# A change to a kernel

A Trainium2 kernel in raw Bass. Each change is traced through the code before it is run; then its result is given, and at the end why.

## The inputs

From the reference program:

~~~python
D_MODEL = 1024
BATCH = 1
SEQ = 256
DEPTH = 1
HEAD_DIM = 64
N_HEADS = D_MODEL // HEAD_DIM
MOBA_HEADS = N_HEADS // 2
DIL_HEADS = N_HEADS - MOBA_HEADS
MOBA_WIDTH = MOBA_HEADS * HEAD_DIM
DIL_WIDTH = DIL_HEADS * HEAD_DIM
MIX_WIDTH = MOBA_WIDTH + DIL_WIDTH
IN_WIDTH = 3 * MIX_WIDTH
MOBA_BLOCK = 256
MOBA_TOPK = 3
MOBA_Q_CHUNK = 32
DIL_PAIRS = ((128, 1), (512, 4), (2048, 16))
DIL_BLOCK = 128
REL_BUCKETS = 32
REL_MAX_EXACT = 16
REL_MAX_DIST = 2048
PEER_HEADS = 8
PEER_N_KEYS = 128
PEER_N_EXPERTS = PEER_N_KEYS * PEER_N_KEYS
PEER_TOPK = 16
PEER_DK = 128
PEER_CHUNK = 128
DEEPNORM_ALPHA = (2 * DEPTH) ** 0.25
DEEPNORM_BETA = (8 * DEPTH) ** -0.25
LN_EPS = 1e-5
NEG_INF = -1e30
kernel_name = "hybrid_moba_dilated_peer_block"
_drawn_inputs = setup_inputs
def setup_inputs(seed: int = 0) -> dict:
    key = jax.random.key(seed)
    ks = jax.random.split(key, 17)
    f32 = jnp.float32
    def nrm(k, shape, s):
        return jax.random.normal(k, shape, f32) * s
    beta = DEEPNORM_BETA
    col_scale = jnp.concatenate([
        jnp.ones((2 * MOBA_WIDTH,), f32), jnp.full((MOBA_WIDTH,), beta, f32),
        jnp.ones((2 * DIL_WIDTH,), f32), jnp.full((DIL_WIDTH,), beta, f32)])
    return {
        "x": nrm(ks[0], (BATCH, SEQ, D_MODEL), 1.0),
        "c": nrm(ks[1], (BATCH, D_MODEL), 1.0),
        "w_ada": nrm(ks[2], (DEPTH, D_MODEL, 6 * D_MODEL), 0.2 * D_MODEL ** -0.5),
        "b_ada": nrm(ks[3], (DEPTH, 6 * D_MODEL), 0.01),
        "w_in": nrm(ks[4], (DEPTH, D_MODEL, IN_WIDTH), D_MODEL ** -0.5) * col_scale,
        "rel_bias": nrm(ks[5], (N_HEADS, REL_BUCKETS), 0.2),
        "gn_moba": 1.0 + nrm(ks[6], (DEPTH, MOBA_WIDTH), 0.02),
        "gn_dil": 1.0 + nrm(ks[7], (DEPTH, DIL_WIDTH), 0.02),
        "w_out": nrm(ks[8], (DEPTH, MIX_WIDTH, D_MODEL), beta * MIX_WIDTH ** -0.5),
        "ln1_g": 1.0 + nrm(ks[9], (DEPTH, D_MODEL), 0.02),
        "ln1_b": nrm(ks[10], (DEPTH, D_MODEL), 0.02),
        "w_q_peer": nrm(ks[11], (DEPTH, D_MODEL, PEER_HEADS * PEER_DK), D_MODEL ** -0.5),
        "sub_keys": nrm(ks[12], (DEPTH, 2, PEER_N_KEYS, PEER_DK // 2), (PEER_DK // 2) ** -0.5),
        "peer_u": nrm(ks[13], (DEPTH, PEER_N_EXPERTS, D_MODEL), beta * D_MODEL ** -0.5),
        "peer_v": nrm(ks[14], (DEPTH, PEER_N_EXPERTS, D_MODEL), beta),
        "ln2_g": 1.0 + nrm(ks[15], (DEPTH, D_MODEL), 0.02),
        "ln2_b": nrm(ks[16], (DEPTH, D_MODEL), 0.02),
    }
def setup_inputs(seed=0):
    import zlib
    import numpy as np
    out = dict(_drawn_inputs(seed))
    spreads = {}
    factors = {'gn_moba': 11.416, 'gn_dil': 12.071, 'ln2_g': 8.351, 'ln2_b': 8.225}
    for name, (base, spread) in spreads.items():
        noise = np.random.default_rng([zlib.crc32(name.encode()), seed]).standard_normal(out[name].shape)
        drawn = base * np.exp(spread * noise) if base else spread * noise
        out[name] = __import__('jax').numpy.asarray(drawn.astype(out[name].dtype))
    for name, factor in factors.items():
        out[name] = (out[name] * factor).astype(out[name].dtype)
    return out
~~~

## The kernel

This version passes the check below. Parts that the changes do not touch are left out, as marked.

~~~python
import math
from contextlib import ExitStack
import numpy as np
import concourse.bass as bass
from concourse import mybir
F32 = mybir.dt.float32
I32 = mybir.dt.int32
U32 = mybir.dt.uint32
ALU = mybir.AluOpType
ACT = mybir.ActivationFunctionType
AX = mybir.AxisListType
P = 128
D = 1024
T = 256
NT = T // P
KC = D // P
HD = 64
NH = 16
CH = 512
BUCKETS = 32
ROW = 384
MASKED = -1e30
ALPHA = 2.0 ** 0.25
EPS = 1e-5
SCALE = HD ** -0.5
PH = 8
NK = 128
TOPK = 16
SLOTS = PH * TOPK
PAIR = 2 * TOPK
TURNS = SLOTS // PAIR
RING = 8
WRING = 4
TAKEN = -3e38
DIAGS = 4
PIECES = 12
EXP_PIECE = 7
STREAM = [("ada", 0), ("ada", 2), ("in", 0), ("ada", 1), ("ada", 3), ("in", 1), ("ada", 4), ("in", 2), ("in", 3), ("ada", 5),
          ("in", 4), ("ada", 6), ("ada", 7), ("ada", 8), ("ada", 9), ("in", 5), ("out", 0), ("ada", 10), ("out", 1), ("q", 0),
          ("ada", 11), ("q", 1)]
LN_PLACE, H_PLACE = 4, 5
W_PLACES = [0, 1, LN_PLACE, 2, 3, H_PLACE, 1, 0, 2, 3, LN_PLACE, H_PLACE, 1, 3, H_PLACE, 2, 1, 3, LN_PLACE, 3]
W_ROUND = [W_PLACES[:n].count(place) for n, place in enumerate(W_PLACES)]
W_ORDER = [0, 2, 1, 3, 4, 5, 6, 7, 8, 9, 10, 11]
BY_PE = {2: (3, 6, 7)}
NARROW = [4, 5, 6, 7, 0, 1]
WIDE = [2, 3] + NARROW
WIDE_FROM = 36
G1, SH2, SC2, G2 = range(4)
UNITS = [(0, 0, 0, 0), (0, 0, 1, 0), (0, 1, 0, 0), (0, 1, 1, 0), (1, 1, 0, 0), (1, 1, 0, 1), (1, 1, 1, 0), (1, 1, 1, 1),
         (1, 0, 0, 0), (1, 0, 0, 1), (1, 0, 1, 0), (1, 0, 1, 1)]
FIRST = (0, 1)
PLAN = (
    [("qkz", 0, 0), ("qkz", 0, 1), ("qkz", 1, 0), ("wsum", 0), ("bias",), ("qkz", 1, 1), ("modp", 0)] + [("modk", 2, k) for k in BY_PE[2]]
    + [("wsum", 2), ("modc", 0), ("qkh", 0, 0), ("qkh", 0, 1), ("wsum", 1), ("modp", 1),
       ("qkh", 1, 0), ("wsum", 3), ("modc", 1), ("qkh", 1, 1), ("qk", 0, 0), ("qk", 0, 1), ("qk", 1, 0), ("qk", 1, 1), ("wsum", 4),
       ("S", 0), ("S", 1), ("v", 0, 0), ("wsum", 5), ("qk", 2, 0), ("Tr", 0), ("Tr", 1), ("modrow", 0), ("madd", 0), ("PV", 0), ("PV", 1),
       ("wsum", 6), ("qk", 2, 1), ("modrow", 1), ("madd", 1), ("yT", 0, 0), ("wsum", 7), ("qk", 3, 0), ("modrow", 2), ("madd", 2), ("wsum", 8),
       ("modrow", 3), ("madd", 3), ("qk", 3, 1), ("wsum", 9), ("S", 2), ("S", 3), ("modrow", 4), ("madd", 4), ("v", 1, 0), ("wsum", 10),
       ("modrow", 5), ("madd", 5), ("Tr", 2), ("Tr", 3), ("wo", 0, 0, 0), ("wsum", 11), ("PV", 2), ("PV", 3), ("ny", 0),
       ("wo", 0, 0, 1), ("yT", 0, 1), ("modrow", 6), ("xa", 0), ("wo", 0, 1, 0), ("wo", 0, 1, 1), ("rows2",), ("madd", 6), ("ln1a", 0),
       ("v", 1, 1), ("free", 0), ("ln1b", 0), ("hT", 0, 0), ("hT", 0, 1), ("S", 4), ("q", 0, 0),
       ("s", 0, 0, 0), ("s", 0, 0, 1), ("Tr", 4), ("modrow", 7)]
    + [("piece", 0, j) for j in range(EXP_PIECE + 1)]
    + [("q", 0, 1), ("free", 1), ("s", 0, 1, 0), ("s", 0, 1, 1)]
    + [("piece", 0, j) for j in range(EXP_PIECE + 1, PIECES)]
    + [("madd", 7), ("S", 5), ("PV", 4), ("v", 0, 1), ("free", 2)]
)
HEAD1 = [(0,), (1, 2), (3,), (4, 5), (6,), (7,), (8,), (9, 10), (11,)]
LAG = 2
BY_DVE = [i for i in range(16, 112) if i % 16 in (2, 4, 5)]
FOLD = 114
BESIDE = {
    0: [("Tr", 5)], 2: [("PV", 5)],
    3: [("S", 6), ("S", 7)], 5: [("Tr", 6), ("Tr", 7)], 7: [("PV", 6), ("PV", 7)], 9: [("S", 8), ("S", 9), ("yT", 1, 1)],
    11: [("Tr", 8), ("Tr", 9)], 13: [("PV", 8), ("PV", 9)],
    15: [("S", 10), ("S", 11)], 17: [("Tr", 10), ("Tr", 11)], 19: [("PV", 10), ("PV", 11)], 20: [("ny", 1)], 21: [("yT", 1, 0)],
    22: [("wo", 1, 1, 1)], 24: [("wo", 1, 1, 0)], 25: [("xa", 1)], 26: [("wo", 1, 0, 1)], 28: [("wo", 1, 0, 0)], 29: [("free", 4), ("ln1a", 1)],
    31: [("ln1b", 1)], 32: [("q", 0, 2)], 34: [("s", 0, 2, 0)], 35: [("s", 0, 2, 1)], 37: [("hT", 1, 0)], 38: [("hT", 1, 1)],
    44: [("q", 0, 3)], 46: [("s", 0, 3, 0)], 47: [("s", 0, 3, 1)], 52: [("q", 1, 2)], 116: [("x1", 0)], 119: [("x1", 1)],
    60: [("q", 1, 3)], 68: [("q", 1, 0)], 76: [("q", 1, 1)],
} | {84 + 2 * i + z: [("s", 1, i, z)] for i in range(4) for z in range(2)} | {96 + 2 * j: [("lnb", j // 2, j % 2)] for j in range(8)}
def gather_steps(i):
    turn, s = divmod(i, TOPK)
    out = [("dot", i)]
    if i < len(HEAD1):
        out += [("piece", 1, j) for j in HEAD1[i]]
    head, j = divmod(i - TOPK // 2, TOPK)
    if head >= 0 and head + 2 < NT * PH and j < PIECES:
        out += [("piece", head + 2, j)]
    out += BESIDE.get(i, [])
    if i >= SLOTS:
        out += {SLOTS + 3: [("ln2a", 0)], SLOTS + 7: [("ln2b", 0)], SLOTS + 10: [("ln2c", 0, n) for n in range(2)]}.get(i, [])
    if i == FOLD:
        out += [("fold",)]
    return out + ([("slot", i - LAG)] if i >= LAG else [])
PLAN += [step for i in range(NT * SLOTS) for step in gather_steps(i)]
PLAN += [("slot", NT * SLOTS - LAG + i) for i in range(LAG)]
PLAN += [("ln2a", 1), ("ln2b", 1), ("ln2c", 1, 0), ("ln2c", 1, 1)]
CHUNK = {key: n for n, key in enumerate(STREAM)}
STEP_BANKS = 6
NO_FILL = ("qkz", "qkh", "modp", "modk", "ny", "xa", "rows2", "ln1a", "ln1b", "x1", "piece", "madd", "wsum", "free", "dot", "slot", "fold", "ln2a", "ln2b", "ln2c")
FILLS = [s for s in PLAN if s[0] not in NO_FILL]
LATE = [("wo", 0, 1, n) for n in range(2)]
PLACE = {s: (n % STEP_BANKS, n // STEP_BANKS) for n, s in enumerate(s for s in FILLS if s not in LATE)}
PLACE |= {s: (STEP_BANKS + n % 2, n // 2) for n, s in enumerate(LATE)}
RING_AT = [(NARROW[i % len(NARROW)] if i < WIDE_FROM else WIDE[(i - WIDE_FROM) % RING]) for i in range(NT * SLOTS)]
RING_ROUND = [RING_AT[:i].count(r) for i, r in enumerate(RING_AT)]
RING_BEFORE = [max((j for j in range(i) if RING_AT[j] == r), default=None) for i, r in enumerate(RING_AT)]
PE_SLOTS = [i for i in range(NT * SLOTS) if i not in BY_DVE]
def unit_heads(u):
    t, g, par, half = UNITS[u]
    b0, n = (0, 4) if t == 0 else (2 * half, 2)
    return b0, n, 8 * g + 4 * par + b0
class Steps:
    def __init__(self, eng, sem):
        self.eng, self.sem, self.n = eng, sem, 0
    def then(self, ins):
        ins.then_inc(self.sem, 1)
        self.n = self.n + 1
    def settle(self):
        self.eng.wait_ge(self.sem, self.n)
def build(nc, A, out):
    ctx = ExitStack()
    with ctx:
        def sb(name, shape, dt=F32):
            return ctx.enter_context(nc.sbuf_tensor(name, shape, dt))
        def sem(name):
            return ctx.enter_context(nc.semaphore(name))
        ring = sb("ring", [P, RING, 2 * D])
        wring = ring[:].rearrange("p r c -> p (r c)").rearrange("p (w k n) -> p w k n", w=WRING, k=KC)
        xT_y = sb("xT_y", [P, KC * T])
# ... lines 133 to 135 left out
        hT = hT_yT[:].rearrange("p (k t) -> p k t", k=KC)
        x = sb("x", [P, NT, D])
        QT_h2T = sb("QT_h2T", [P, KC * T])
        QT = QT_h2T[:].rearrange("p (b t) -> p b t", b=KC)
        h2T = [part.rearrange("p (k c) -> p k c", k=KC) for part in (xT_y[:, 0:D], QT_h2T[:, D:2 * D])]
        KT_qT = sb("KT_qT", [P, KC * T])
        KT = KT_qT[:].rearrange("p (b t) -> p b t", b=KC)
        qT = KT_qT[:].rearrange("p (t h c) -> p t h c", t=NT, h=PH)
        V_x1 = sb("V_x1", [P, NT, D])
        H_s = sb("H_s", [P, NH * T])
# ... lines 146 to 149 left out
        yT = [part.rearrange("p (k c) -> p k c", k=KC) for part in (h2_0[:], hT_yT[:, 0:D])]
        h2 = (h2_0[:], T_h2[:, 0:D])
        mod = sb("mod", [P, 4, D])
        lnw = sb("lnw", [P, 4, D])
        places = [wring[:, n] for n in range(WRING)] + [tile[:].rearrange("p r (k n) -> p (r k) n", n=CH) for tile in (lnw,)]
        places += [H_s[:].rearrange("p (k n) -> p k n", n=CH)]
        ln1 = H_s[:, NT * D:].rearrange("p (r c) -> p r c", r=2)
        patches = [tile.rearrange("p (k n) -> p k n", n=CH) for tile in (xT_y[:, D:2 * D], H_s[:, 0:D], H_s[:, D:2 * D], V_x1[:, 1, :])]
        halves = {"high": (T_h2[:, NT * D:], H_s[:, NT * D:])}
        acc = sb("acc", [P, 4, CH])
        dve_sum = hT_yT[:, D:2 * D]
        nought = acc[0:1, 3, :]
# ... lines 162 to 172 left out
        ones = sb("ones", [P, P])
# ... lines 174 to 177 left out
        modc = sb("modc", [P, 2 * KC])
        gn = sb("gn", [P, KC])
        skT = sb("skT", [P, NK])
        epsc = sb("epsc", [P, 1])
        spare = sb("spare", [P, 1])
# ... lines 183 to 185 left out
        ystat = sb("ystat", [P, NT, 3, 2])
        lnst = sb("lnst", [P, 2 * NT, 6])
        junk = sb("junk", [P, D], mybir.dt.bfloat16)
        diag = sb("diag", [P, DIAGS, P])
        swork = sb("swork", [P, 2, NK])
        v16 = sb("v16", [P, 2, TOPK])
        i16 = sb("i16", [P, 2, TOPK], U32)
# ... lines 193 to 207 left out
        bank = [ctx.enter_context(nc.psum_tensor(f"bank{i}", [P, CH], F32))[:] for i in range(8)]
# ... lines 209 to 211 left out
        c_in, badac_in, bias_in, xT_in, consts_in, x_in, rows_in, ln1_in, gnsk_in = (sem(n) for n in (
            "c_in", "badac_in", "bias_in", "xT_in", "consts_in", "x_in", "rows_in", "ln1_in", "gnsk_in"))
        lnw_in = sem("lnw_in")
        rows_zero, rows_one = sem("rows_zero"), sem("rows_one")
        patch_in = [sem(f"patch_in{i}") for i in range(len(patches))]
        wq_in = {"high": sem("wq_high_in"), "low": sem("wq_low_in")}
        biasrow_out, hankel_in = sem("biasrow_out"), sem("hankel_in")
# ... lines 219 to 225 left out
        dve_step, act_step = sem("dve_step"), sem("act_step")
        best_ready, bexp_ready, e_ready, g_ready = sem("best_ready"), sem("bexp_ready"), sem("e_ready"), sem("g_ready")
        slot_in = [sem(f"slot_in{i}") for i in range(RING)]
        ring_free, slot_done, dve_slot_done, weight_ready = sem("ring_free"), sem("slot_done"), sem("dve_slot_done"), sem("weight_ready")
        dots_ready, diag_ready = sem("dots_ready"), sem("diag_ready")
        f_taken, out_ready, out_done = sem("f_taken"), sem("out_ready"), sem("out_done")
        def tile_sum(t):
            return (bank[STEP_BANKS:], bank[:2])[t]
        def spent(eng, i):
            if i in BY_DVE:
                eng.wait_ge(dve_slot_done, BY_DVE.index(i) + 1)
            else:
                eng.wait_ge(slot_done, PE_SLOTS.index(i) + 1)
        def filled(eng, step):
            b, n = PLACE[step]
            eng.wait_ge(bank_full[b], n + 1)
            return bank[b]
        def freed(step):
            return bank_free[PLACE[step][0]]
        def settle_bank(eng, step):
            b, n = PLACE[step]
            eng.wait_ge(bank_free[b], n + 1)
        def arrived(eng, n, z):
            eng.wait_ge(w_in[W_PLACES[n]][z], 16 * (W_ROUND[n] + 1))
        def chunk(eng, key):
            n = CHUNK[key]
            arrived(eng, n, 0)
            arrived(eng, n, 1)
            return places[W_PLACES[n]]
        def query_weights(eng, t, i):
            if t == 0 and i < 2:
                return lambda k, w=chunk(eng, ("q", 0)): w[:, k, :]
            part = "low" if i < 2 else "high"
            eng.wait_ge(wq_in[part], 32)
            w = [half.rearrange("p (k n) -> p k n", n=CH) for half in halves[part]]
            return lambda k: w[k // (KC // 2)][:, k % (KC // 2), :]
        def query_T(t, i):
            return qT_first[i] if t == 0 and i < 2 else qT[:, t, 2 * i:2 * i + 2]
        def summed(eng, c):
            eng.wait_ge(acc_ready, W_ORDER.index(c) + 1)
        block = ctx.enter_context(nc.Block())
        @block.sync
        def _(sp):
            sp.dma_start(cin[:], A["c"]).then_inc(c_in, 16)
            def load(key, halves=(0, 1)):
                n = CHUNK[key]
                src = A["w"][n].rearrange("p (k n) -> p k n", k=KC)
                for z in halves:
                    half = slice(KC // 2 * z, KC // 2 * (z + 1))
                    sp.dma_start(places[W_PLACES[n]][:, half], src[:, half]).then_inc(w_in[W_PLACES[n]][z], 16)
# ... lines 276 to 309 left out
            load(("out", 0))
            summed(sp, 8)
            load(("ada", 10))
            summed(sp, 9)
            sp.wait_ge(hT_ready, KC)
            last = A["w"][CHUNK[("ada", 11)]].rearrange("p (k n) -> p k n", k=KC)
            for i, patch in enumerate(patches):
                sp.dma_start(patch, last[:, 2 * i:2 * i + 2]).then_inc(patch_in[i], 16)
            filled(sp, ("qk", 3, 1))
            load(("out", 1))
            sp.dma_start(ln1.rearrange("p r c -> p (r c)"), A["ln"][:, 0:2 * D].broadcast_to([P, 2 * D])).then_inc(ln1_in, 16)
            summed(sp, 10)
            load(("q", 0))
            def load_half(part, z):
                n = CHUNK[("q", 1 if part == "high" else 0)]
                sp.dma_start(halves[part][z], A["w"][n, :, 2 * D * z:2 * D * z + 2 * D]).then_inc(wq_in[part], 16)
            sp.wait_ge(rows2_ready, 1)
            load_half("high", 1)
# ... lines 328 to 346 left out
        def _(pe):
            def open_bank(step):
                b, n = PLACE[step]
                if n:
                    pe.wait_ge(bank_free[b], n)
                return bank[b], bank_full[b]
            def product(dst, lhs, rhs, n=KC):
                for k in range(n):
                    last = nc.tensor.matmul(dst, lhs(k), rhs(k), start=(k == 0), stop=(k == n - 1))
                return last
            def slot(i):
                t, s = divmod(i, SLOTS)
                m = PE_SLOTS.index(i)
                pe.wait_ge(diag_ready, m + 1)
                for n in range(2):
                    last = nc.tensor.matmul(tile_sum(t)[n], diag[:, m % DIAGS, :],
                                            ring[:, RING_AT[i], D + CH * n:D + CH * n + CH],
                                            start=(s == 0), stop=(s == SLOTS - 1))
                last.then_inc(slot_done, 1)
            def column_sums(dst, c, opened):
                summed(pe, c)
                for j in range(4):
                    last = nc.tensor.matmul(dst[:, 4 * c + j:4 * c + j + 1], acc[:, c, P * j:P * j + P], ones[:, 0:1],
                                            start=not opened, stop=not opened or (c == 2 and j == 3))
                return last
            def projection(dst, c, i, parts):
                n = CHUNK[("in", (0, 1, 3, 4)[c])]
                w = places[W_PLACES[n]]
                for j in range(2):
                    for k in range(KC // 2 * parts[0], KC // 2 * (parts[-1] + 1)):
                        if i == 0 and j == 0 and k % (KC // 2) == 0:
                            arrived(pe, n, 2 * k // KC)
                        if c == 0 and i == 0 and j == 0:
                            pe.wait_ge(hT_ready, k + 1)
                        last = nc.tensor.matmul(dst[:, T * j:T * j + T], w[:, k, P * (2 * i + j):P * (2 * i + j) + P],
                                                hT[:, k, :], start=(k == 0 and c >= 2), stop=(k == KC - 1 and (j == 1 or c >= 2)))
                return last
            for step in PLAN:
                kind = step[0]
                if kind == "fold":
                    pe.wait_ge(dve_slot_done, len(BY_DVE))
                    for n in range(2):
                        nc.tensor.matmul(tile_sum(0)[n], ident, dve_sum[:, CH * n:CH * n + CH], start=False, stop=False)
                if kind == "slot" and step[1] not in BY_DVE:
                    i = step[1]
                    if i == 0:
                        for late in LATE:
                            settle_bank(pe, late)
                    if i == SLOTS:
                        for b in range(2):
                            pe.wait_ge(bank_free[b], sum(1 for place in PLACE.values() if place[0] == b))
                    slot(i)
                if kind == "modp":
                    pe.wait_ge(set_ready, 1)
                    dst, _ = open_bank(("modc", step[1]))
                    if step[1] == 0:
                        nc.tensor.matmul(dst[:, 0:2 * KC], nought[:, 0:P], nought[:, 0:2 * KC], start=True, stop=False)
                    column_sums(dst, step[1], step[1] == 0)
                if kind == "modk":
                    c, k = step[1:]
                    n = CHUNK[("ada", c)]
                    arrived(pe, n, 2 * k // KC)
                    pe.wait_ge(cact_ready, 1)
                    for j in range(4):
                        nc.tensor.matmul(bank[PLACE[("modc", 0)][0]][:, 4 * c + j:4 * c + j + 1], places[W_PLACES[n]][:, k, P * j:P * j + P],
                                         cact[:, k:k + 1], start=False, stop=False)
                if kind == "qkz":
                    pe.wait_ge(set_ready, 1)
                    nc.tensor.matmul(open_bank(("qk",) + step[1:])[0], nought[:, 0:P], nought, start=True, stop=False)
# ... lines 416 to 420 left out
                if kind == "bias":
                    pe.wait_ge(bias_in, 48)
                    nc.tensor.matmul(dst[0:NH, 0:ROW], relT[:], onehot, start=True, stop=True).then_inc(full, 1)
                elif kind == "modc":
                    column_sums(dst, 2 + step[1], step[1] == 0).then_inc(full, 1)
# ... lines 426 to 508 left out
        def _(act):
# ... lines 510 to 524 left out
            def route_exp(head):
                act.wait_ge(best_ready, head + 1)
                nc.scalar.activation(bexp[:], bdiff[:], ACT.Exp, accum_out=bsum[:, 0:1]).then_inc(bexp_ready, 1)
            def weigh(i):
                r = i % PAIR
                act.wait_ge(dots_ready, i + 1)
                own.then(nc.scalar.activation(gel[:, r:r + 1], pre[:, r:r + 1], ACT.Gelu))
                if i % TOPK == 0:
                    act.wait_ge(g_ready, i // TOPK + 1)
                own.settle()
                ins = nc.scalar.mul(weight[:, r:r + 1], gel[:, r:r + 1], g_all[:, i:i + 1])
                if i in BY_DVE:
                    ins.then_inc(weight_ready, 1)
                    return
                own.then(ins)
                own.settle()
                m = PE_SLOTS.index(i)
                if m >= DIAGS:
                    act.wait_ge(slot_done, m - DIAGS + 1)
                nc.scalar.mul(diag[:, m % DIAGS, :], ident, weight[:, r:r + 1]).then_inc(diag_ready, 1)
            def load_sqrt():
                own.settle()
                own.then(nc.scalar.activation(spare[:], epsc[:], ACT.Sqrt))
            def evacuate(step, dst, src):
                nc.scalar.copy(dst, src).then_inc(freed(step), 1)
            def deviation(i, z):
                load_sqrt()
                act.wait_ge(mean_ready, i + 1)
                own.settle()
                own.then(nc.scalar.activation(junk[:], z, ACT.Square, bias=lnst[:, i, 2:3], accum_out=lnst[:, i, 3:4]))
                own.settle()
                nc.scalar.activation(lnst[:, i, 4:5], lnst[:, i, 3:4], ACT.Sqrt, bias=epsc[:], scale=1.0 / D).then_inc(std_ready, 1)
            for step in PLAN:
                kind = step[0]
                if kind == "madd":
                    m = step[1]
                    src = filled(act, ("modrow", m))
                    evacuate(("modrow", m), mod[:, m // 2, CH * (m % 2):CH * (m % 2) + CH], src[:])
                elif kind == "qk":
                    c, i = step[1:]
                    dst = (QT, KT)[c % 2][:, 4 * (c // 2) + 2 * i:4 * (c // 2) + 2 * i + 2, :]
                    evacuate(step, dst, filled(act, step)[:].rearrange("p (j t) -> p j t", j=2))
                elif kind == "v":
                    g, t = step[1:]
                    if t == 1:
                        summed(act, 11)
                    evacuate(step, V_x1[:, t, CH * g:CH * g + CH], filled(act, step)[:])
                elif kind == "S":
                    t = UNITS[step[1]][0]
                    _, n, _ = unit_heads(step[1])
                    keys = P * (t + 1)
                    act.wait_ge(negmax_ready, step[1] + 1)
                    for j in range(n):
                        part = prob[:, step[1] % 2, keys * j:keys * j + keys]
                        last = nc.scalar.activation(part, part, ACT.Exp, bias=negmax[:, step[1], j:j + 1],
                                                    accum_out=psum_p[:, step[1], j:j + 1])
                    last.then_inc(exp_ready, 1)
                elif kind == "Tr":
                    if step[1] >= 2:
# ... lines 584 to 586 left out
                elif kind == "ny":
# ... lines 588 to 596 left out
                    nc.scalar.activation(ystat[:, t, 1, :], ystat[:, t, 0, :], ACT.Sqrt, bias=epsc[:],
                                         scale=1.0 / CH).then_inc(sq_ready, 1)
                elif kind == "lnb":
                    r, n = step[1:]
# ... lines 601 to 609 left out
                    evacuate(step, query_T(t, i), filled(act, step)[:, 0:2 * P].rearrange("p (j c) -> p j c", j=2))
                elif kind == "s":
                    t, i, z = step[1:]
                    evacuate(step, scores[:, t, 2 * i:2 * i + 2, z, :], filled(act, step)[:, 0:2 * P].rearrange("p (j n) -> p j n", j=2))
                elif kind == "piece" and step[2] == EXP_PIECE:
                    route_exp(step[1])
                elif kind == "free":
                    if step[1] == 0:
                        filled(act, ("v", 1, 1))
                        act.sem_inc(ring_free, 2)
                    elif step[1] == 1:
                        filled(act, ("q", 0, 1))
                        act.sem_inc(ring_free, 2)
                    elif step[1] == 2:
                        filled(act, ("v", 0, 1))
                        act.sem_inc(ring_free, 2)
                    else:
                        for g in range(2):
                            filled(act, ("wo", 1, g, 0))
                        act.sem_inc(ring_free, 2)
                elif kind == "dot":
                    weigh(step[1])
                elif kind == "ln2a":
                    deviation(NT + step[1], V_x1[:, step[1], :])
        @block.vector
        def _(dve):
            own = Steps(dve, dve_step)
            nc.vector.memset(nought, 0.0)
            nc.vector.memset(ones[:], 1.0)
            nc.vector.memset(epsc[:], EPS).then_inc(set_ready, 1)
            dve.wait_ge(tanh_ready, 1)
            own.then(nc.vector.tensor_scalar(ctanh[:], ctanh[:], 1.0, 0.5, ALU.add, ALU.mult))
# ... lines 642 to 657 left out
            def gate(t, g):
                for n in range(2):
                    half = slice(CH * n, CH * n + CH)
                    src = filled(dve, ("wo", t, g, n))
                    nc.vector.scalar_tensor_tensor(acc[:, n, :], src, ystat[:, t, 2, g:g + 1], mod[:, G1, half],
                                                   ALU.mult, ALU.mult).then_inc(freed(("wo", t, g, n)), 1)
            def centre(i, z, gain, dst):
                dve.wait_ge(mean_ready, i + 1)
                own.then(nc.vector.scalar_tensor_tensor(dst, z, lnst[:, i, 2:3], gain, ALU.add, ALU.mult))
            def inverse(i):
                dve.wait_ge(std_ready, i + 1)
                nc.vector.reciprocal(lnst[:, i, 5:6], lnst[:, i, 4:5]).then_inc(inverse_ready, 1)
            def scale(i, centred, offset, dst):
                own.settle()
                dve.wait_ge(inverse_ready, i + 1)
                return nc.vector.scalar_tensor_tensor(dst, centred, lnst[:, i, 5:6], offset, ALU.mult, ALU.add)
            def dot(i):
                r = RING_AT[i]
                dve.wait_ge(slot_in[r], 16 * (RING_ROUND[i] + 1))
                nc.vector.tensor_tensor_reduce(ring[:, r, 0:D], ring[:, r, 0:D], h2[i // SLOTS], 1.0, 0.0,
                                               ALU.mult, ALU.add, pre[:, i % PAIR:i % PAIR + 1]).then_inc(dots_ready, 1)
            def add_slot(i):
                m, r = BY_DVE.index(i), i % PAIR
                dve.wait_ge(weight_ready, m + 1)
                values = ring[:, RING_AT[i], D:2 * D]
                if m == 0:
                    filled(dve, ("v", 0, 1))
                    ins = nc.vector.tensor_scalar(dve_sum, values, weight[:, r:r + 1], None, ALU.mult)
                else:
                    dve.wait_ge(dve_slot_done, m)
                    ins = nc.vector.scalar_tensor_tensor(dve_sum, values, weight[:, r:r + 1], dve_sum, ALU.mult, ALU.add)
                ins.then_inc(dve_slot_done, 1)
# ... lines 690 to 745 left out
            for step in PLAN:
# ... lines 747 to 751 left out
                elif kind == "modc":
# ... lines 753 to 761 left out
                    for k in range(KC // 2 * h, KC // 2 * (h + 1)):
                        nc.vector.tensor_scalar(hT[:, k, :], xT[:, k, :], modc[:, KC + k:KC + k + 1], modc[:, k:k + 1],
                                                ALU.mult, ALU.add).then_inc(hT_ready, 1)
                elif kind == "wsum":
                    c = step[1]
                    n = CHUNK[("ada", c)]
                    patched = c == 11
                    if patched:
                        dve.wait_ge(patch_in[0], 16)
                    else:
                        w = places[W_PLACES[n]]
# ... lines 773 to 778 left out
                    if c < 4:
                        own.then(nc.vector.tensor_scalar(part, first, cact[:, 0:1], None, ALU.mult))
                    else:
                        dve.wait_ge(rows_one, 1)
                        row = mod[:, (c - 4) // 2, CH * (c % 2):CH * (c % 2) + CH]
                        own.then(nc.vector.scalar_tensor_tensor(part, first, cact[:, 0:1], row, ALU.mult, ALU.add))
                    ks = [k for k in range(1, KC) if k not in BY_PE.get(c, ())]
                    for k in ks:
                        if patched and k % 2 == 0:
                            dve.wait_ge(patch_in[k // 2], 16)
                        if not patched and k == KC // 2:
                            arrived(dve, n, 1)
                        own.settle()
                        row = patches[k // 2][:, k % 2, :] if patched else w[:, k, :]
                        ins = nc.vector.scalar_tensor_tensor(part, row, cact[:, k:k + 1], part, ALU.mult, ALU.add)
                        if k != ks[-1]:
                            own.then(ins)
# ... lines 796 to 901 left out
                elif kind == "ln2c":
                    t, n = step[1:]
                    half = slice(CH * n, CH * n + CH)
                    scale(NT + t, h2[t][:, half], lnw[:, 3, half], V_x1[:, t, half]).then_inc(out_ready, 1)
        @block.gpsimd
        def _(pool):
            nc.gpsimd.memset(mod[:], 0.0).then_inc(rows_zero, 1)
            pool.wait_ge(rows_in, 16)
            nc.gpsimd.tensor_scalar(mod[0:1, G1, :], mod[0:1, G1, :], 1.0, None, ALU.add)
            nc.gpsimd.tensor_scalar(mod[0:1, SC2:G2 + 1, :], mod[0:1, SC2:G2 + 1, :], 1.0, None, ALU.add).then_inc(rows_one, 1)
            for i in range(NT * SLOTS):
                r = RING_AT[i]
                if i % TOPK == 0:
                    pool.wait_ge(e_ready, i // TOPK + 1)
                if RING_BEFORE[i] is None:
                    pool.wait_ge(ring_free, 1 + sum(before is None for before in RING_BEFORE[:i]))
                else:
                    spent(pool, RING_BEFORE[i])
                nc.gpsimd.indirect_dma_start(ring[:, r, :], None, A["experts"],
                                             bass.IndirectOffsetOnAxis(ap=e_all[:, i:i + 1], axis=0)).then_inc(slot_in[r], 16)
def shape_constants():
    dist = (T - 1) - np.arange(ROW)
    n = np.maximum(dist, 1).astype(np.float32)
    large = BUCKETS // 2 + (np.log(n / 16) / math.log(2048 / 16) * 16).astype(np.int32)
    bucket = np.where(dist < 16, np.maximum(dist, 0), np.minimum(large, BUCKETS - 1))
    onehot = ((np.arange(BUCKETS)[:, None] == bucket) & (dist >= 0)).astype(np.float32)
    times = sum(((dist % d == 0) & (dist >= 0) & (dist <= w)).astype(np.int32) for w, d in ((128, 1), (512, 4), (2048, 16)))
    moba = np.where(dist >= 0, 0.0, MASKED)
    dil = np.where(times > 0, np.log(np.maximum(times, 1)), MASKED)
    maskrow = np.concatenate([np.tile(moba, (NH // 2, 1)), np.tile(dil, (NH // 2, 1))]).astype(np.float32)
    consts = np.concatenate([np.eye(P), np.eye(P)[::-1], np.tile(np.arange(TOPK), (P, 1))], 1).astype(np.float32)
    return onehot, maskrow, consts
def kernel(**inputs):
# ... lines 935 to 937 left out
    def columns(v):
        return v.reshape(-1, P).T
    def chunks(w):
        return w.reshape(KC, P, -1, CH).transpose(2, 1, 0, 3).reshape(-1, P, KC * CH)
# ... lines 942 to 960 left out
    for name, v in arrays.items():
        v = np.ascontiguousarray(v)
        feeds[f"in_{name}"] = v
        A[name] = nc.dram_tensor(f"in_{name}", v.shape, mybir.dt.from_np(v.dtype), kind="ExternalInput").ap()
    A["scratch"] = nc.dram_tensor("scratch", (NH, ROW), F32, kind="Internal").ap()
    out = nc.dram_tensor("out_x", (1, T, D), F32, kind="ExternalOutput").ap()
# ... lines 967 to 970 left out
~~~

## The check

Each version is built for the chip and then run in the instruction-level simulator with its race detector on. The run must end, and the outputs must be finite and agree with the reference within bounds. A version can fail by a data race, a semaphore race, a deadlock, NaN or inf, wrong values, a read of memory that it has not written, or a refusal by the build. The simulator fills memory that was never written with NaN and refuses most reads of bytes that still belong to an earlier tile.

## Change 1, to the kernel above

~~~diff
--- before.py
+++ after.py
@@ -42,43 +42,43 @@
 W_PLACES = [0, 1, LN_PLACE, 2, 3, H_PLACE, 1, 0, 2, 3, LN_PLACE, H_PLACE, 1, 3, H_PLACE, 2, 1, 3, LN_PLACE, 3]
 W_ROUND = [W_PLACES[:n].count(place) for n, place in enumerate(W_PLACES)]
 W_ORDER = [0, 2, 1, 3, 4, 5, 6, 7, 8, 9, 10, 11]
-BY_PE = {2: (3, 6, 7)}
+BY_PE = {2: (3, 7)}
 NARROW = [4, 5, 6, 7, 0, 1]
 WIDE = [2, 3] + NARROW
-WIDE_FROM = 36
+WIDE_FROM = 44
 G1, SH2, SC2, G2 = range(4)
 UNITS = [(0, 0, 0, 0), (0, 0, 1, 0), (0, 1, 0, 0), (0, 1, 1, 0), (1, 1, 0, 0), (1, 1, 0, 1), (1, 1, 1, 0), (1, 1, 1, 1),
          (1, 0, 0, 0), (1, 0, 0, 1), (1, 0, 1, 0), (1, 0, 1, 1)]
 FIRST = (0, 1)
 PLAN = (
-    [("qkz", 0, 0), ("qkz", 0, 1), ("qkz", 1, 0), ("wsum", 0), ("bias",), ("qkz", 1, 1), ("modp", 0)] + [("modk", 2, k) for k in BY_PE[2]]
-    + [("wsum", 2), ("modc", 0), ("qkh", 0, 0), ("qkh", 0, 1), ("wsum", 1), ("modp", 1),
-       ("qkh", 1, 0), ("wsum", 3), ("modc", 1), ("qkh", 1, 1), ("qk", 0, 0), ("qk", 0, 1), ("qk", 1, 0), ("qk", 1, 1), ("wsum", 4),
-       ("S", 0), ("S", 1), ("v", 0, 0), ("wsum", 5), ("qk", 2, 0), ("Tr", 0), ("Tr", 1), ("modrow", 0), ("madd", 0), ("PV", 0), ("PV", 1),
-       ("wsum", 6), ("qk", 2, 1), ("modrow", 1), ("madd", 1), ("yT", 0, 0), ("wsum", 7), ("qk", 3, 0), ("modrow", 2), ("madd", 2), ("wsum", 8),
-       ("modrow", 3), ("madd", 3), ("qk", 3, 1), ("wsum", 9), ("S", 2), ("S", 3), ("modrow", 4), ("madd", 4), ("v", 1, 0), ("wsum", 10),
-       ("modrow", 5), ("madd", 5), ("Tr", 2), ("Tr", 3), ("wo", 0, 0, 0), ("wsum", 11), ("PV", 2), ("PV", 3), ("ny", 0),
-       ("wo", 0, 0, 1), ("yT", 0, 1), ("modrow", 6), ("xa", 0), ("wo", 0, 1, 0), ("wo", 0, 1, 1), ("rows2",), ("madd", 6), ("ln1a", 0),
-       ("v", 1, 1), ("free", 0), ("ln1b", 0), ("hT", 0, 0), ("hT", 0, 1), ("S", 4), ("q", 0, 0),
-       ("s", 0, 0, 0), ("s", 0, 0, 1), ("Tr", 4), ("modrow", 7)]
+    [("qkz", 0, 0), ("qkz", 0, 1), ("qkz", 1, 0), ("wsum", 0), ("bias",), ("qkz", 1, 1), ("modz", 0), ("warm", 2), ("modk", 2, 3), ("modp", 0), ("warm", 1),
+     ("modk", 2, 7), ("warm", 1), ("wsum", 2), ("modc", 0), ("qkh", 0, 0), ("qkh", 0, 1), ("wsum", 1), ("modp", 1),
+     ("qkh", 1, 0), ("wsum", 3), ("modc", 1), ("qkh", 1, 1), ("qk", 0, 0), ("qk", 0, 1), ("qk", 1, 0), ("qk", 1, 1), ("wsum", 4),
+     ("S", 0), ("S", 1), ("v", 0, 0), ("wsum", 5), ("qk", 2, 0), ("Tr", 0), ("Tr", 1), ("modrow", 0), ("madd", 0), ("PV", 0), ("PV", 1),
+     ("wsum", 6), ("qk", 2, 1), ("modrow", 1), ("madd", 1), ("wsum", 7), ("yT", 0, 0), ("qk", 3, 0), ("modrow", 2), ("madd", 2), ("wsum", 8),
+     ("modrow", 3), ("madd", 3), ("qk", 3, 1), ("wsum", 9), ("S", 2), ("S", 3), ("modrow", 4), ("madd", 4), ("v", 1, 0), ("wsum", 10),
+     ("modrow", 5), ("madd", 5), ("Tr", 2), ("Tr", 3), ("wo", 0, 0, 0), ("PV", 2), ("PV", 3), ("ny", 0),
+     ("wo", 0, 0, 1), ("yT", 0, 1), ("modrow", 6), ("xa", 0), ("wo", 0, 1, 0), ("wo", 0, 1, 1), ("rows2",), ("madd", 6), ("ln1a", 0),
+     ("v", 1, 1), ("ln1b", 0), ("hT", 0, 0), ("hT", 0, 1), ("S", 4), ("wsum", 11), ("q", 0, 0),
+     ("s", 0, 0, 0), ("s", 0, 0, 1), ("Tr", 4), ("modrow", 7)]
     + [("piece", 0, j) for j in range(EXP_PIECE + 1)]
-    + [("q", 0, 1), ("free", 1), ("s", 0, 1, 0), ("s", 0, 1, 1)]
+    + [("q", 0, 1), ("s", 0, 1, 0), ("s", 0, 1, 1)]
     + [("piece", 0, j) for j in range(EXP_PIECE + 1, PIECES)]
-    + [("madd", 7), ("S", 5), ("PV", 4), ("v", 0, 1), ("free", 2)]
+    + [("madd", 7), ("S", 5), ("PV", 4), ("v", 0, 1), ("gelu",)]
 )
 HEAD1 = [(0,), (1, 2), (3,), (4, 5), (6,), (7,), (8,), (9, 10), (11,)]
 LAG = 2
-BY_DVE = [i for i in range(16, 112) if i % 16 in (2, 4, 5)]
+BY_DVE = [i for i in range(16, 112) if i % 16 in (2, 4, 5, 12)]
 FOLD = 114
 BESIDE = {
-    0: [("Tr", 5)], 2: [("PV", 5)],
-    3: [("S", 6), ("S", 7)], 5: [("Tr", 6), ("Tr", 7)], 7: [("PV", 6), ("PV", 7)], 9: [("S", 8), ("S", 9), ("yT", 1, 1)],
-    11: [("Tr", 8), ("Tr", 9)], 13: [("PV", 8), ("PV", 9)],
-    15: [("S", 10), ("S", 11)], 17: [("Tr", 10), ("Tr", 11)], 19: [("PV", 10), ("PV", 11)], 20: [("ny", 1)], 21: [("yT", 1, 0)],
-    22: [("wo", 1, 1, 1)], 24: [("wo", 1, 1, 0)], 25: [("xa", 1)], 26: [("wo", 1, 0, 1)], 28: [("wo", 1, 0, 0)], 29: [("free", 4), ("ln1a", 1)],
-    31: [("ln1b", 1)], 32: [("q", 0, 2)], 34: [("s", 0, 2, 0)], 35: [("s", 0, 2, 1)], 37: [("hT", 1, 0)], 38: [("hT", 1, 1)],
-    44: [("q", 0, 3)], 46: [("s", 0, 3, 0)], 47: [("s", 0, 3, 1)], 52: [("q", 1, 2)], 116: [("x1", 0)], 119: [("x1", 1)],
-    60: [("q", 1, 3)], 68: [("q", 1, 0)], 76: [("q", 1, 1)],
+    1: [("vcopy", 0, 1)], 5: [("Tr", 5)], 7: [("PV", 5)],
+    8: [("S", 6), ("S", 7)], 10: [("Tr", 6), ("Tr", 7)], 12: [("PV", 6), ("PV", 7)], 13: [("yT", 1, 1)],
+    14: [("S", 8), ("S", 9)], 16: [("Tr", 8), ("Tr", 9)], 18: [("PV", 8), ("PV", 9)],
+    20: [("S", 10), ("S", 11)], 22: [("Tr", 10), ("Tr", 11)], 24: [("PV", 10), ("PV", 11)], 25: [("ny", 1)], 26: [("yT", 1, 0)],
+    27: [("q", 0, 2)], 29: [("s", 0, 2, 0)], 30: [("s", 0, 2, 1)], 31: [("wo", 1, 1, 1)], 33: [("wo", 1, 1, 0)], 34: [("xa", 1)],
+    36: [("wo", 1, 0, 1)], 38: [("wo", 1, 0, 0)], 39: [("ln1a", 1)], 41: [("ln1b", 1)], 44: [("hT", 1, 0)], 45: [("hT", 1, 1)],
+    52: [("q", 0, 3)], 54: [("s", 0, 3, 0)], 55: [("s", 0, 3, 1)], 62: [("q", 1, 2)], 68: [("q", 1, 3)], 74: [("q", 1, 0)], 80: [("q", 1, 1)],
+    116: [("x1", 0)], 119: [("x1", 1)],
 } | {84 + 2 * i + z: [("s", 1, i, z)] for i in range(4) for z in range(2)} | {96 + 2 * j: [("lnb", j // 2, j % 2)] for j in range(8)}
 def gather_steps(i):
     turn, s = divmod(i, TOPK)
@@ -99,11 +99,11 @@
 PLAN += [("ln2a", 1), ("ln2b", 1), ("ln2c", 1, 0), ("ln2c", 1, 1)]
 CHUNK = {key: n for n, key in enumerate(STREAM)}
 STEP_BANKS = 6
-NO_FILL = ("qkz", "qkh", "modp", "modk", "ny", "xa", "rows2", "ln1a", "ln1b", "x1", "piece", "madd", "wsum", "free", "dot", "slot", "fold", "ln2a", "ln2b", "ln2c")
+NO_FILL = ("qkz", "qkh", "modz", "modp", "modk", "warm", "vcopy", "gelu", "ny", "xa", "rows2", "ln1a", "ln1b", "x1", "piece", "madd", "wsum", "dot", "slot", "fold", "ln2a", "ln2b", "ln2c")
 FILLS = [s for s in PLAN if s[0] not in NO_FILL]
-LATE = [("wo", 0, 1, n) for n in range(2)]
-PLACE = {s: (n % STEP_BANKS, n // STEP_BANKS) for n, s in enumerate(s for s in FILLS if s not in LATE)}
-PLACE |= {s: (STEP_BANKS + n % 2, n // 2) for n, s in enumerate(LATE)}
+APART = [("bias",), ("modc", 0)] + [("wo", 0, 1, n) for n in range(2)]
+PLACE = {s: (n % STEP_BANKS, n // STEP_BANKS) for n, s in enumerate(s for s in FILLS if s not in APART)}
+PLACE |= {s: (STEP_BANKS + n % 2, n // 2) for n, s in enumerate(APART)}
 RING_AT = [(NARROW[i % len(NARROW)] if i < WIDE_FROM else WIDE[(i - WIDE_FROM) % RING]) for i in range(NT * SLOTS)]
 RING_ROUND = [RING_AT[:i].count(r) for i, r in enumerate(RING_AT)]
 RING_BEFORE = [max((j for j in range(i) if RING_AT[j] == r), default=None) for i, r in enumerate(RING_AT)]
@@ -151,10 +151,13 @@
         h2 = (h2_0[:], T_h2[:, 0:D])
         mod = sb("mod", [P, 4, D])
         lnw = sb("lnw", [P, 4, D])
+        diag = sb("diag", [P, DIAGS, P])
         places = [wring[:, n] for n in range(WRING)] + [tile[:].rearrange("p r (k n) -> p (r k) n", n=CH) for tile in (lnw,)]
         places += [H_s[:].rearrange("p (k n) -> p k n", n=CH)]
         ln1 = H_s[:, NT * D:].rearrange("p (r c) -> p r c", r=2)
-        patches = [tile.rearrange("p (k n) -> p k n", n=CH) for tile in (xT_y[:, D:2 * D], H_s[:, 0:D], H_s[:, D:2 * D], V_x1[:, 1, :])]
+        patches = [xT_y[:, D:2 * D].rearrange("p (k n) -> p k n", n=CH), H_s[:, 0:2 * D].rearrange("p (k n) -> p k n", n=CH), V_x1[:, 1:2, 0:CH],
+                   diag[:].rearrange("p (r i) c -> p r (i c)", r=1)]
+        patch_of = [(i, k) for i, patch in enumerate(patches) for k in range(patch.shape[1])]
         halves = {"high": (T_h2[:, NT * D:], H_s[:, NT * D:])}
         acc = sb("acc", [P, 4, CH])
         dve_sum = hT_yT[:, D:2 * D]
@@ -186,7 +189,6 @@
         ystat = sb("ystat", [P, NT, 3, 2])
         lnst = sb("lnst", [P, 2 * NT, 6])
         junk = sb("junk", [P, D], mybir.dt.bfloat16)
-        diag = sb("diag", [P, DIAGS, P])
         swork = sb("swork", [P, 2, NK])
         v16 = sb("v16", [P, 2, TOPK])
         i16 = sb("i16", [P, 2, TOPK], U32)
@@ -212,7 +214,7 @@
         c_in, badac_in, bias_in, xT_in, consts_in, x_in, rows_in, ln1_in, gnsk_in = (sem(n) for n in (
             "c_in", "badac_in", "bias_in", "xT_in", "consts_in", "x_in", "rows_in", "ln1_in", "gnsk_in"))
         lnw_in = sem("lnw_in")
-        rows_zero, rows_one = sem("rows_zero"), sem("rows_one")
+        rows_zero = sem("rows_zero")
         patch_in = [sem(f"patch_in{i}") for i in range(len(patches))]
         wq_in = {"high": sem("wq_high_in"), "low": sem("wq_low_in")}
         biasrow_out, hankel_in = sem("biasrow_out"), sem("hankel_in")
@@ -226,7 +228,7 @@
         dve_step, act_step = sem("dve_step"), sem("act_step")
         best_ready, bexp_ready, e_ready, g_ready = sem("best_ready"), sem("bexp_ready"), sem("e_ready"), sem("g_ready")
         slot_in = [sem(f"slot_in{i}") for i in range(RING)]
-        ring_free, slot_done, dve_slot_done, weight_ready = sem("ring_free"), sem("slot_done"), sem("dve_slot_done"), sem("weight_ready")
+        slot_done, dve_slot_done, weight_ready = sem("slot_done"), sem("dve_slot_done"), sem("weight_ready")
         dots_ready, diag_ready = sem("dots_ready"), sem("diag_ready")
         f_taken, out_ready, out_done = sem("f_taken"), sem("out_ready"), sem("out_done")
         def tile_sum(t):
@@ -310,13 +312,14 @@
             load(("out", 0))
             summed(sp, 8)
             load(("ada", 10))
+            filled(sp, ("qk", 3, 1))
+            load(("out", 1))
             summed(sp, 9)
             sp.wait_ge(hT_ready, KC)
             last = A["w"][CHUNK[("ada", 11)]].rearrange("p (k n) -> p k n", k=KC)
             for i, patch in enumerate(patches):
-                sp.dma_start(patch, last[:, 2 * i:2 * i + 2]).then_inc(patch_in[i], 16)
-            filled(sp, ("qk", 3, 1))
-            load(("out", 1))
+                n = patch_of.index((i, 0))
+                sp.dma_start(patch, last[:, n:n + patch.shape[1]]).then_inc(patch_in[i], 16)
             sp.dma_start(ln1.rearrange("p r c -> p (r c)"), A["ln"][:, 0:2 * D].broadcast_to([P, 2 * D])).then_inc(ln1_in, 16)
             summed(sp, 10)
             load(("q", 0))
@@ -390,18 +393,23 @@
                 if kind == "slot" and step[1] not in BY_DVE:
                     i = step[1]
                     if i == 0:
-                        for late in LATE:
-                            settle_bank(pe, late)
+                        for step_apart in APART:
+                            settle_bank(pe, step_apart)
                     if i == SLOTS:
                         for b in range(2):
                             pe.wait_ge(bank_free[b], sum(1 for place in PLACE.values() if place[0] == b))
                     slot(i)
                 if kind == "modp":
                     pe.wait_ge(set_ready, 1)
-                    dst, _ = open_bank(("modc", step[1]))
-                    if step[1] == 0:
-                        nc.tensor.matmul(dst[:, 0:2 * KC], nought[:, 0:P], nought[:, 0:2 * KC], start=True, stop=False)
+                    dst = bank[PLACE[("modc", 0)][0]] if step[1] == 0 else open_bank(("modc", 1))[0]
                     column_sums(dst, step[1], step[1] == 0)
+                if kind == "modz":
+                    nc.tensor.matmul(open_bank(("modc", 0))[0][:, 0:2 * KC], nought[:, 0:P], nought[:, 0:2 * KC], start=True, stop=False)
+                if kind == "warm":
+                    w = places[W_PLACES[CHUNK[("ada", 0)]]]
+                    arrived(pe, CHUNK[("ada", 0)], 0)
+                    for _ in range(step[1]):
+                        nc.tensor.matmul(bank[STEP_BANKS - 1][:, 0:T], ones[:], w[:, 0, 0:T], start=True, stop=True)
                 if kind == "modk":
                     c, k = step[1:]
                     n = CHUNK[("ada", c)]
@@ -559,16 +567,20 @@
                 if kind == "madd":
                     m = step[1]
                     src = filled(act, ("modrow", m))
-                    evacuate(("modrow", m), mod[:, m // 2, CH * (m % 2):CH * (m % 2) + CH], src[:])
+                    part = mod[:, m // 2, CH * (m % 2):CH * (m % 2) + CH]
+                    if m // 2 == SH2:
+                        evacuate(("modrow", m), part, src[:])
+                    else:
+                        nc.scalar.activation(part, src[:], ACT.Identity, bias=ones[:, 0:1]).then_inc(freed(("modrow", m)), 1)
                 elif kind == "qk":
                     c, i = step[1:]
                     dst = (QT, KT)[c % 2][:, 4 * (c // 2) + 2 * i:4 * (c // 2) + 2 * i + 2, :]
                     evacuate(step, dst, filled(act, step)[:].rearrange("p (j t) -> p j t", j=2))
-                elif kind == "v":
+                elif (kind == "v" and step[1:] != (0, 1)) or kind == "vcopy":
                     g, t = step[1:]
-                    if t == 1:
+                    if t == 1 and g == 0:
                         summed(act, 11)
-                    evacuate(step, V_x1[:, t, CH * g:CH * g + CH], filled(act, step)[:])
+                    evacuate(("v", g, t), V_x1[:, t, CH * g:CH * g + CH], filled(act, ("v", g, t))[:])
                 elif kind == "S":
                     t = UNITS[step[1]][0]
                     _, n, _ = unit_heads(step[1])
@@ -613,20 +625,9 @@
                     evacuate(step, scores[:, t, 2 * i:2 * i + 2, z, :], filled(act, step)[:, 0:2 * P].rearrange("p (j n) -> p j n", j=2))
                 elif kind == "piece" and step[2] == EXP_PIECE:
                     route_exp(step[1])
-                elif kind == "free":
-                    if step[1] == 0:
-                        filled(act, ("v", 1, 1))
-                        act.sem_inc(ring_free, 2)
-                    elif step[1] == 1:
-                        filled(act, ("q", 0, 1))
-                        act.sem_inc(ring_free, 2)
-                    elif step[1] == 2:
-                        filled(act, ("v", 0, 1))
-                        act.sem_inc(ring_free, 2)
-                    else:
-                        for g in range(2):
-                            filled(act, ("wo", 1, g, 0))
-                        act.sem_inc(ring_free, 2)
+                elif kind == "gelu":
+                    own.settle()
+                    own.then(nc.scalar.activation(spare[:], epsc[:], ACT.Gelu))
                 elif kind == "dot":
                     weigh(step[1])
                 elif kind == "ln2a":
@@ -779,17 +780,17 @@
                     if c < 4:
                         own.then(nc.vector.tensor_scalar(part, first, cact[:, 0:1], None, ALU.mult))
                     else:
-                        dve.wait_ge(rows_one, 1)
+                        dve.wait_ge(rows_in, 16)
                         row = mod[:, (c - 4) // 2, CH * (c % 2):CH * (c % 2) + CH]
                         own.then(nc.vector.scalar_tensor_tensor(part, first, cact[:, 0:1], row, ALU.mult, ALU.add))
                     ks = [k for k in range(1, KC) if k not in BY_PE.get(c, ())]
                     for k in ks:
-                        if patched and k % 2 == 0:
-                            dve.wait_ge(patch_in[k // 2], 16)
+                        if patched and patch_of[k][1] == 0:
+                            dve.wait_ge(patch_in[patch_of[k][0]], 16)
                         if not patched and k == KC // 2:
                             arrived(dve, n, 1)
                         own.settle()
-                        row = patches[k // 2][:, k % 2, :] if patched else w[:, k, :]
+                        row = patches[patch_of[k][0]][:, patch_of[k][1], :] if patched else w[:, k, :]
                         ins = nc.vector.scalar_tensor_tensor(part, row, cact[:, k:k + 1], part, ALU.mult, ALU.add)
                         if k != ks[-1]:
                             own.then(ins)
@@ -906,15 +907,14 @@
         @block.gpsimd
         def _(pool):
             nc.gpsimd.memset(mod[:], 0.0).then_inc(rows_zero, 1)
-            pool.wait_ge(rows_in, 16)
-            nc.gpsimd.tensor_scalar(mod[0:1, G1, :], mod[0:1, G1, :], 1.0, None, ALU.add)
-            nc.gpsimd.tensor_scalar(mod[0:1, SC2:G2 + 1, :], mod[0:1, SC2:G2 + 1, :], 1.0, None, ALU.add).then_inc(rows_one, 1)
+            empty = {4: [("v", 1, 1)], 6: [("q", 0, 1)], 0: [("v", 0, 1)], 2: [("wo", 1, g, 0) for g in range(2)]}
             for i in range(NT * SLOTS):
                 r = RING_AT[i]
                 if i % TOPK == 0:
                     pool.wait_ge(e_ready, i // TOPK + 1)
                 if RING_BEFORE[i] is None:
-                    pool.wait_ge(ring_free, 1 + sum(before is None for before in RING_BEFORE[:i]))
+                    for step in empty[r // 2 * 2]:
+                        filled(pool, step)
                 else:
                     spent(pool, RING_BEFORE[i])
                 nc.gpsimd.indirect_dma_start(ring[:, r, :], None, A["experts"],
~~~

### Trace

1. Hunks in order.
 - BY_PE loses k=6; WIDE_FROM goes from 36 to 44; PLAN gets `modz`, `warm`, `gelu` and `vcopy`, loses `free`, and moves `wsum 11` from before `PV 2` to just before `q 0 0`. BY_DVE gains residue 12 and BESIDE is rescheduled.
 - APART puts `bias` and `modc 0` on banks 6/7. `diag` is declared earlier and becomes a patch; patches become 2+4+1+1 rows with `patch_of`. `rows_one` and `ring_free` go.
 - SP loads `out 1` earlier. PE gains `modz` and `warm`. ACT adds 1 in `madd`, delays the copy of `v 0 1`, and waits on sum 11 only for g=0. DVE waits on `rows_in` and follows `patch_of`. Pool waits through `empty`.

2. Bank map. Fills outside APART run modc1→bank 0, qk00→1, qk01→2, qk10→3, qk11→4, S0→5. APART gives bias 6, modc0 7, wo010 6 (round 1), wo011 7 (round 1). `warm` writes `bank[STEP_BANKS - 1]`, which is bank 5, before S0 on the same engine. The matmul page says matmuls complete in program order, so the two PE writes are ordered, and the four `qkz` banks are others.

3. `modz` precedes `modk 2 3`. It opens bank 7 with start=True over columns 0:16. Then `modk`, `modp 0` and `modc 0` use start=False, so every column starts from zero. `nought` is written before `set_ready`, on which the earlier `qkz` waited. DVE now does k=1,2,4,5,6 for c=2, and k=4 still triggers `arrived(dve, n, 1)`; PE does 3 and 7. All eight rows are covered once.

4. Does `warm` read place 0 while `("in", 2)` is loaded there? The guard of that load is in lines left out. The next load in STREAM order before it, `("ada", 4)`, goes to place 1, which `modk` reads, so a PE-side signal after `modk` is needed there anyway. Not decided by printed lines.

5. Banks 6/7 as `tile_sum(0)`: slot 0 runs `settle_bank(pe, step_apart)` for all four APART steps, and wo010 waits `bank_free[6]` ≥ 1 through `open_bank`. Ordered.

6. Rows. The +1 moves to `nc.scalar.activation(part, src[:], ACT.Identity, bias=ones[:, 0:1])` for G1, SC2 and G2; m=2,3 (SH2) copy. Row 0 reaches the sums once either way, so values agree. DVE reads `mod` after `rows_in` ≥ 16, and ACT overwrites it after `filled` of modrow, itself after the sum.

7. Pool. Slot i=0 uses ring 4: `filled(("v",1,1))`, the reader of place 2. Rings 6/7 wait q01 (place 3), rings 0/1 wait v01 (place 0), and rings 2/3, first at i=44, wait wo100 and wo110, issued at 38 and 33. Those PE steps precede gather 44's consumers, so there is no cycle.

8. `vcopy` at i=1: v01 is fill 48, bank 0. Bank 0 is next wanted by fill 54 (Tr 7, at i=10). ACT gets past `weigh(1)` first; that needs gathers 0 and 1 on rings 4 and 5. No circle.

9. BY_DVE has 24 entries, the last 108; its add comes at step 110, before FOLD 114. `spent` uses the same list, so counts match.

10. Patches: `patch_of` is (0,0),(0,1),(1,0)…(1,3),(2,0),(3,0). SP slices last[0:2], [2:6], [6:7], [7:8]. DVE waits when the second entry is 0, that is at k=0,2,6,7. The diag view is [128,1,512]. Consistent.

11. Does ACT write `diag` too early? `weigh(0)` runs before `vcopy`'s `summed(act, 11)`. But `madd 7` precedes it on ACT and waits `filled` of modrow 7, the product over sum 11; and dot 0 follows wsum 11 on DVE. V_x1[:,1,0:512] is written by vcopy only after `summed(act, 11)`, and v11 writes columns 512:1024, outside the patch. Both close.

12. Now patch 1, H_s[:, 0:2048]. Who writes those bytes next? `evacuate(step, scores[:, t, 2 * i:2 * i + 2, z, :], ...)` on ACT. The declaration of `scores` is left out, but its size is 2·8·2·128 = 4096 columns, exactly H_s (NH·T), and the name H_s, with `high` and `ln1` confined to the t=1 half, agrees. Then s000 writes columns 0:128 and 256:384, which are row k=2 of `ada 11`.

13. What orders that write after DVE's read of k=2 in `wsum 11`? Formerly ACT's step `v 1 1` (t == 1) did `summed(act, 11)` before every `s`. The new test `if t == 1 and g == 0` removes it there; the remaining wait is in `vcopy` at i=1, after all four t=0 score copies of heads 0–3.

14. Other paths. ACT at s000 waits only `filled`. PE fills q00 (fill 38) and s000 (39), whose banks are freed by yT01 (32) and modrow 6 (33); s001 needs v11 (34). None follows wsum 11. The `q 0` weights are loaded after `summed(sp, 10)`. `modrow 7`, PE's wait on sum 11, is fill 42, after s001. ACT's S 4 waits `negmax_ready` ≥ 5, a DVE signal from before `wsum 11`. So PE and ACT can run q00, s000 and s001 while DVE still waits for patches or multiplies. The PE and ACT lines for `q` are partly left out, so a wait hidden there cannot be excluded; the old code had no need for one.

15. PLAN order alone (`wsum 11` before `q 0 0`) does not order DVE against ACT: the Trainium skill's overview states that engines run in parallel and synchronize only through semaphores.

16. Weighing: banks, rows, ring release and diag close. The removed `summed(act, 11)` ahead of the score copies leaves an unordered write after read on H_s, resting on the unprinted alias of `scores`. The forecast is a data race between ACT's s000 copy and DVE's wsum 11 read.

Verdict before the run: it fails with a data race (chance of passing: 40 in 100).

### Result

The version failed with a data race.

~~~text
RaceCondition: Single-core race (core 0)
WRITE(H_s) without proper synchronization with prior op READ(H_s) which is DVE instruction #143, but this WRITE is only synchronized with DVE instructions through #140.
Prior Instruction I-4153 : DVE TensorScalarPtr wait:S[dve_step]>=92 out=[dt.float32@acc_set+1536:[[2048, 128], [1, 512]]] in=[dt.float32@H_s_set:[[4096, 128], [1, 512]], dt.float32@cact_set+2:[[8, 128], [1, 1]], dt.float32@acc_set+1536:[[2048, 128], [1, 512]]] op0=AluOpType.mult reverse0=False op1=AluOpType.add reverse1=False apply_transpose=False is_tensor_scalar_addr=False is_scalar_tensor_tensor=True is_tensor_tensor_scan=False negate_second_output=False  update:S[dve_step]++1
Current Instruction I-1888 : ACT TensorCopy wait:S[bank_full3]>=7 out=[dt.float32@H_s_set:[[4096, 128], [256, 2], [1, 128]]] in=[dt.float32@bank3_set:[[512, 128], [1, 256]]]  update:S[bank_free3]++1
~~~

## Trying a fix

Steps 12 to 14 found this fault. ACT's I-1888 waits for `bank_full3` ≥ 7: `s 0 0 0`, fill 39. DVE's #143, I-4153, reads row k=2 at H_s offset 0. A wait on sum 11 must precede the score copies; before `v 1 1` ACT would stall too early.

~~~diff
--- before.py
+++ after.py
@@ -51,4 +51,5 @@
          (1, 0, 0, 0), (1, 0, 0, 1), (1, 0, 1, 0), (1, 0, 1, 1)]
 FIRST = (0, 1)
+FIRST_SCORE = ("s", 0, 0, 0)
 PLAN = (
     [("qkz", 0, 0), ("qkz", 0, 1), ("qkz", 1, 0), ("wsum", 0), ("bias",), ("qkz", 1, 1), ("modz", 0), ("warm", 2), ("modk", 2, 3), ("modp", 0), ("warm", 1),
@@ -623,4 +624,6 @@
                 elif kind == "s":
                     t, i, z = step[1:]
+                    if step == FIRST_SCORE:
+                        summed(act, 11)
                     evacuate(step, scores[:, t, 2 * i:2 * i + 2, z, :], filled(act, step)[:, 0:2 * P].rearrange("p (j n) -> p j n", j=2))
                 elif kind == "piece" and step[2] == EXP_PIECE:
~~~

The wait for `acc_ready` ≥ 12 puts every score copy after the last DVE read of the patches, since later copies follow on ACT. `wsum 11` precedes `s 0 0 0` in PLAN, and its patch loads wait on earlier steps only, so no circle appears in the printed lines. No count changes. The risk is a second race in the rescheduled steps after this point, such as the ring or bank reuse beside the gathers, which the first message would have hidden. Chance of passing: 77 in 100.

The patched version passed the check.

The run confirms that `summed(act, 11)` before `s 0 0 0` cures the fault on H_s; the patched version was not run on a chip. The wait is wider than needed: it also covers rows k=6 and k=7, outside H_s. That ACT "would stall too early" before `v 1 1` rests on left-out lines; no run tested it.

## Why change 1 failed

The rule that decides the case comes from the Trainium skill: engines run in parallel and synchronize only through semaphores. Before the change, ACT's in-order wait on sum 11 in `v 1 1` also protected every later score copy, though its own purpose was the copy to V_x1. The change narrowed that wait to `g == 0` and also moved `wsum 11` behind `S 4`. In its old place, before `PV 2`, the reads came ahead of DVE's work for `S 4`; ACT waits there on `negmax_ready`, which step 14 takes for a DVE signal, though the lines that raise it are left out. With both orderings gone, a chip could overwrite weights before DVE reads them; no run on a chip tested whether the timing allows it.

The trace in hindsight. The forecast before the first run was right. Step 13 decided it, with step 12 naming the bytes and step 14 recounting the other orderings. Recounted: `patch_of` opens new patches at k=0, 2, 6, 7; BY_DVE has 24 entries, the last 108. Step 3 lists only seven of the eight rows it counts; the eighth, k=0, is DVE's first product.

Step 12 inferred that `scores` lies in H_s from its size; the message's H_s write confirms it. Step 14 left open a wait hidden in the `q` lines; the message shows none that orders this pair. Step 4 rested on left-out load guards; the patched version keeps the `warm` steps and passes, so the simulator raises nothing there.

To carry over. When a wait inside one step is narrowed or moved later, or the work it guards is moved, list every later read, write or signal on that engine that relied on the wait, including accesses through another name for the same buffer, and see that a semaphore wait still orders each; one wait ahead of the first can cover those that follow it on the engine.
